# A change to a kernel

A Trainium2 kernel in raw Bass. Each change is traced through the code before it is run; then its result is given, and at the end why.

## The inputs

From the reference program:

~~~python
D_MODEL = 1024
BATCH = 1
SEQ = 256
DEPTH = 2
N_HEADS = 16
N_KV_GROUPS = 2
HEADS_PER_GROUP = N_HEADS // N_KV_GROUPS
HEAD_DIM = 64
N_KV_PARTS = 6
N_BRANCH = 3
L_CMP = 32
STRIDE_CMP = 16
L_SLC = 64
N_SEL = 16
WINDOW = 512
Q_CHUNK = 64
CONV_WIDTH = 31
FFN_HIDDEN = -(-(8 * D_MODEL) // (3 * 256)) * 256
EPS = 1e-6
NEG = -1e30
FORCE = 1e9
DEPTH_2 = 1
N_MEM = 256
D_MIX = D_MODEL
ML_HEADS = 4
ML_DH = D_MIX // 2 // ML_HEADS
ML_W = ML_HEADS * ML_DH
ML_CHUNK = 64
CONV_W = 4
FX_HEADS = 8
FX_DH = (D_MIX - ML_W) // FX_HEADS
FX_W = FX_HEADS * FX_DH
Q_BLOCK = 128
X_HEADS = 4
X_DH = D_MODEL // X_HEADS
D_FF = 4 * D_MODEL
IN_SIZES = (2 * ML_W, ML_W, ML_W, ML_HEADS, ML_HEADS, FX_W, FX_W, FX_W, FX_HEADS)
IN_COLS = 4 * ML_W + 2 * ML_HEADS + 3 * FX_W + FX_HEADS
_drawn_inputs = setup_inputs
def setup_inputs(seed=0):
    out = dict(first_inputs(seed))
    for name, value in second_inputs(seed + 1).items():
        if name != "x":
            out[name + "_2"] = value
    return out
def setup_inputs(seed=0):
    import zlib
    import numpy as np
    out = dict(_drawn_inputs(seed))
    spreads = {}
    factors = {'a_ln_b': 3.12,
     'cmp_pos_k': 8.0,
     'b_norm': 4.921,
     'ml_conv_b_2': 8.0,
     'ml_b_i_2': 64.0,
     'ml_b_f_2': 34.936,
     'fx_b_f_2': 26.168,
     'ln_x_2': 5.077,
     'ln_mem_2': 3.583}
    for name, (base, spread) in spreads.items():
        noise = np.random.default_rng([zlib.crc32(name.encode()), seed]).standard_normal(out[name].shape)
        drawn = base * np.exp(spread * noise) if base else spread * noise
        out[name] = __import__('jax').numpy.asarray(drawn.astype(out[name].dtype))
    for name, factor in factors.items():
        out[name] = (out[name] * factor).astype(out[name].dtype)
    return out
~~~

## The kernel

This version passes the check below. Parts that the changes do not touch are left out, as marked.

~~~python
from contextlib import ExitStack
import concourse.bass as bass
from concourse import mybir
F32 = mybir.dt.float32
F32R = mybir.dt.float32r
ACT = mybir.ActivationFunctionType
ALU = mybir.AluOpType
AX = mybir.AxisListType
P = 128
S, D = 256, 1024
TT = S // P
KT = D // P
# ... lines 13 to 24 left out
RAWS, SPLITS = 4, 3
SLOT = 2048
# ... lines 27 to 33 left out
CONV, FFN0, NSA, FFN1, MEM, MID, IN2, CROSS, FF, LAST = range(10)
def build_kernel(nc, a, out):
# ... lines 36 to 41 left out
    with ctx:
# ... lines 43 to 46 left out
        def sem(name):
            return ctx.enter_context(nc.semaphore(name))
        raw = [sb(f"raw{i}", [P, SLOT]) for i in range(RAWS)]
        split_slot = [halves(f"split{i}", [P, SLOT]) for i in range(SPLITS)]
        h = sb("h", [P, TT, D])
        scaled = sb("scaled", [P, TT, D])
        xn_both = sb("xn", [P, 2, KT, S], F32R)
        xn = xn_both[:, 0, :, :], xn_both[:, 1, :, :]
# ... lines 55 to 57 left out
        PAD = TAPS - 1
# ... lines 59 to 102 left out
        bank = [ctx.enter_context(nc.psum_tensor(f"bank{i}", [P, 512], F32)) for i in range(8)]
        def weights_of(i):
            return pt[:, i % 4, :] if i % 4 < 2 else scaled[:, i % 4 - 2, :]
# ... lines 106 to 115 left out
        taps = vf[0:TAPS + TAPS2, 0:D]
# ... lines 117 to 123 left out
        SQUARES = [slice(2, 5), slice(0, 2), slice(5, 7), slice(7, 8)]
        tile_sum = softf[:, 0:S]
        LAST_BANK = [5, 6]
        FIRST_BANK = [[0, 7], [1, 6]]
# ... lines 128 to 145 left out
        row = scaled[0:FXH, :, :].rearrange("p a b -> p (a b)").rearrange("p (r t) -> p r t", t=S)
# ... lines 147 to 154 left out
        NSA_PIECES = [slice(0, 128), slice(128, 256), slice(288, 544), slice(544, 800)]
# ... lines 156 to 162 left out
        raw_loaded = [sem(f"raw_loaded{i}") for i in range(RAWS)]
        split_hi = sem("split_hi")
        split_lo = sem("split_lo")
        slots_used = sem("slots_used")
        x_loaded = [sem("x_loaded0"), sem("x_loaded1")]
        vecs_loaded = sem("vecs_loaded")
        taps_loaded = sem("taps_loaded")
        pos_loaded = sem("pos_loaded")
        vecs_loaded_pool = sem("vecs_loaded_pool")
        small_loaded = sem("small_loaded")
# ... lines 173 to 178 stand in the diff
        conv_link = sem("conv_link")
        quad_set = sem("quad_set")
        quad_taps_turned = sem("quad_taps_turned")
# ... lines 182 to 206 left out
        xn_ready = sem("xn_ready")
# ... lines 208 to 211 left out
        up_done = sem("up_done")
        gate_act = sem("gate_act")
        first_tile = sem("first_tile")
        x_scaled = sem("x_scaled")
        vecs_loaded_late = sem("vecs_loaded_late")
# ... lines 217 to 288 left out
        chunks, chunk_of, freed, is_split, used_cols = [], {}, [], [], []
        def chunk(stage, parts, by=None, to_split=True, cols=SLOT):
            chunk_of.setdefault(stage, []).append(len(chunks))
            used_cols.append(cols)
            chunks.append(parts)
            freed.append(by or (slots_used, 1 + sum(sm is slots_used for sm, _ in freed)))
            is_split.append(to_split)
        def kn(s, n, k=KT):
            return s[:, 0:k * n].rearrange("p (k n) -> p k n", n=n)
        def by_rows(w):
            return w.rearrange("(k p) n -> p k n", p=P)
        def wide(stage, w, start, width, by=None):
            chunk(stage, [(lambda s: kn(s, width), by_rows(w)[:, :, start:start + width])], by,
                  cols=KT * width)
        def pair(stage, w, start, other, by):
            chunk(stage, [(lambda s, b=b: kn(s, 256)[:, :, P * b:P * b + P], by_rows(w)[:, :, c:c + P])
                          for b, c in enumerate((start, other))], by)
        def half_rows(stage, w, start, by):
            for k in range(2):
                chunk(stage, [(lambda s: kn(s, 512, 4), by_rows(w)[:, 4 * k:4 * k + 4, start:start + 512])],
                      by if k else None)
        def tall(stage, w, k, acc, tiles):
            chunk(stage, [(lambda s: kn(s, D, 2), by_rows(w)[:, k:k + 2, :])],
                  (acc_done, acc) if k + 2 == tiles else None)
        def residual(stage, w, acc):
            for c in range(2):
                half_rows(stage, w, 512 * c, (acc_done, acc + 2 * c + 2))
# ... lines 316 to 326 stand in the diff
        residual("pw2", a["a_pw2_w"][0], 0)
        def ffn_chunks(which, acc):
            stage, w, down = f"ffn{which}", a["ffn_w_in"][which], a["ffn_w_out"][which]
            for g in range(FC + 1):
                if g < FC:
                    for ft in (2 * g, 2 * g + 1):
                        pair(stage + "_in", w, P * ft, F + P * ft, (up_done, UP0[stage] + ft + 1))
# ... lines 334 to 339 left out
        def phi_chunk(b, name):
            chunk("phi", [(lambda s, q=q: s[DH * q:DH * q + DH, 0:16 * DH].rearrange("p (m e) -> p m e", e=DH),
# ... lines 342 to 345 left out
        wide("gates", a["b_w_in"][0], D, 48, (q_done, 1))
# ... lines 347 to 360 left out
        chunk("rows", [(lambda s, n=n, m=m: kn(s, ROWS)[:, :, 32 * n:32 * n + m], by_rows(w_in2)[:, :, c0:c0 + m])
                       for n, (c0, m) in enumerate(((2048, 32), (2052, 32), (3592, 8)))], (in2_done, 12), cols=KT * ROWS)
        for c in range(4):
            wide("xkv_k", a["w_xkv_2"][0], 256 * c, 256, (xkv_done, c + 1))
        for c in range(2):
            half_rows("xkv_v", a["w_xkv_2"][0], D + 512 * c, (xkv_done, 4 + 2 * c + 2))
# ... lines 367 to 370 left out
        for g in range(17):
            if g < 16:
                wide("ff_in", a["w_ff1_2"][0], 256 * g, 256, (up_done, UP0["ff"] + g + 1))
# ... lines 374 to 377 left out
        def loads_through(c):
            return 16 * sum(len(chunks[i]) for i in range(c % RAWS, c + 1, RAWS))
        def lo_count(c):
            return split_lo, nth[c] + 1
        def splitter(emit):
            at = [0]
            def through(c):
                while at[0] <= min(c, len(chunks) - 1):
                    if is_split[at[0]]:
                        emit(at[0], nth[at[0]])
                    at[0] += 1
# ... lines 389 to 393 left out
        turning = [CONV, FFN0, NSA, FFN1, IN2, MEM, CROSS, FF]
        gains = {CONV: [("a_norm", 0)], FFN0: [("ffn_norm", 0)], NSA: [("kv_norm", 0), ("b_norm", 0)],
                 FFN1: [("ffn_norm", 8)], IN2: [("ln1_2", 0)], MEM: [("ln_mem_2", 0)],
                 CROSS: [("ln_x_2", 0)], FF: [("ln2_2", 0)]}
        xn_before, n = {}, 0
        for k in turning:
            xn_before[k] = n
# ... lines 401 to 420 left out
        def tok(t):
            return slice(P * t, P * t + P)
        block = ctx.enter_context(nc.Block())
        vec_loads, tap_loads, pos_loads = [], [], []
        for name, rows in VECS:
            s = a[name]
            vec_loads.append((vecs[col[name]:col[name] + rows, :],
                              s.rearrange("(k p) -> k p", p=P) if len(s.shape) == 1 else
                              s.rearrange("a (k p) -> (a k) p", p=P)))
        for rows in (slice(0, 16), slice(16, TAPS)):
            tap_loads.append((taps[rows, :], a["a_dw_w"][0][rows, :]))
        tap_loads.append((taps[TAPS:TAPS + TAPS2, :], a["ml_conv_w_2"][0]))
# ... lines 433 to 439 stand in the diff
            for t in range(TT):
                sp.dma_start(h[:, t, :], a["x"][0].rearrange("(t p) n -> p t n", p=P)[:, t, :]
                             ).then_inc(x_loaded[t], 16)
            def shifted_copies(ft):
                n = CONV_PE.index(ft)
                slot = n % RING
                sp.wait_ge(u_stored[n], 16)
                if n == 0:
                    sp.wait_ge(quad_set, RING)
                if n >= RING:
                    sp.wait_ge(quad_done, n - RING + 1)
                for g in range(NQ):
                    w = SPAN - (g == NQ - 1)
                    sp.dma_start(quad_u[QUAD * g:QUAD * g + QUAD, slot, :, 0:w],
# ... lines 454 to 456 left out
            for c, parts in enumerate(chunks):
                for ft in conv_at.get(c, []):
                    shifted_copies(ft)
                if c == max(conv_at):
                    sp.wait_ge(quad_loaded[(len(CONV_PE) - 1) % RING], 16 * NQ * (len(CONV_PE) // RING))
                if c >= RAWS:
                    last = c - RAWS
                    if is_split[last]:
# ... lines 465 to 470 stand in the diff
                sp.wait_ge(out_ready, t + 1)
                sp.dma_start(out[0].rearrange("(t p) n -> p t n", p=P)[:, t, :],
                             scaled[:, t, :]).then_inc(out_stored, 16)
            sp.wait_ge(out_stored, 32)
        @block.gpsimd
        def _(pool):
            nc.gpsimd.memset(ident[:, :], 0.0).then_inc(pool_step, 1)
            nc.gpsimd.memset(nhalf[:, :], -0.5).then_inc(pool_step, 1)
            nc.gpsimd.memset(eps_col[:, :], EPS).then_inc(pool_step, 1)
# ... lines 480 to 488 stand in the diff
                    c = TT * k + t
                    pool.wait_ge(ss_ready, c + 1)
# ... lines 491 to 495 left out
            nc.gpsimd.memset(mean_w[:, :], 1.0 / D).then_inc(pool_step, 1)
# ... lines 497 to 549 left out
            for k in (CROSS, FF, LAST):
                root(k)
        @block.scalar
# ... lines 553 to 561 stand in the diff
                n = used_cols[c]
                nc.scalar.activation(split_slot[m % SPLITS][0][:, 0:n], raw[c % RAWS][:, 0:n],
                                     ACT.Copy).then_inc(split_hi, 1)
            through = splitter(split)
            def square(k, src, t, ready):
                sc.wait_ge(*ready)
                nc.scalar.activation(scaled[:, t, :], src[:, t, :], ACT.Square, scale=D ** -0.5,
# ... lines 569 to 571 left out
            def diagonals_of(k):
# ... lines 573 to 576 left out
                for t in range(TT):
# ... lines 578 to 583 left out
                    nc.scalar.activation(root_diag[:, t, :], ident[:, :], ACT.Copy,
                                         scale=scale).then_inc(root_diag_ready, 1)
            def take_hi(k, which=0, ns=range(4)):
                name, off = gains[k][which]
                for n in ns:
                    if which == 0:
                        sc.wait_ge(turned, 4 * turning.index(k) + n + 1)
                    if k == MEM:
                        sc.wait_ge(*((rows_read, n + 1) if n < 3 else (in2_done, 12)))
                    for kt in (2 * n, 2 * n + 1):
# ... lines 594 to 599 stand in the diff
                through(last + (2 if k in (NSA, IN2) else 1))
                take_hi(k, ns=(0, 1))
                through(last + 2)
# ... lines 603 to 606 left out
            for t in range(TT):
                square(CONV, h, t, (x_loaded[t], 16))
                sc.wait_ge(ss_ready, TT * CONV + t + 1)
                nc.scalar.activation(msq[:, TT * CONV + t:TT * CONV + t + 1], ssq[:, TT * CONV + t:TT * CONV + t + 1],
                                     ACT.Sqrt, bias=eps_col[:, :]).then_inc(first_root, 1)
            for dst, src in tap_loads:
                sc.dma_start(dst, src).then_inc(taps_loaded, 16)
            through(0)
            sc.wait_ge(pre_copied, 1)
            take_hi(CONV, ns=(0, 1))
            through(1)
            take_hi(CONV, ns=(2, 3))
            for dst, src in pos_loads:
                sc.dma_start(dst, src).then_inc(pos_loaded, 16)
# ... lines 621 to 630 left out
            def small_loads():
                for b, name in enumerate(("phi_k_w2", "phi_v_w2")):
                    sc.dma_start(phi2[:, b, :], a[name]).then_inc(small_loaded, 16)
                sc.dma_start(gain_row[:, :], a["a_pw2_b"].broadcast_to([P, D])).then_inc(bias_loaded, 16)
# ... lines 635 to 638 left out
            for ft in range(KT):
# ... lines 640 to 644 left out
                sc.wait_ge(up_done, ft + 1)
                if ft >= 4:
                    sc.wait_ge(glu_done, ft - 3)
                nc.scalar.activation(softf[:, S * (ft % 4):S * (ft % 4) + S],
                                     bank[FIRST_BANK[ft][1] if ft < 2 else ft % 4][:, S:2 * S], ACT.Sigmoid,
# ... lines 650 to 671 left out
            for t in range(TT):
                for ft in range(KT):
# ... lines 674 to 680 left out
                    if first or ft % 2:
                        part = (slice(None), slice(ft if first else ft - 1, ft + 1), tok(t))
                        sc.wait_ge(silu_ready, n + 1)
                        nc.scalar.activation(xn[0][part], v[part], ACT.Copy).then_inc(silu_hi, 1)
            def ffn_act(which, between=None):
                stage = f"ffn{which}"
                def copy_gate(ft):
                    b = slice(S * (ft % 4), S * (ft % 4) + S)
                    sc.wait_ge(first_tile, WIDE0[stage] // 2 + ft + 1)
                    nc.scalar.activation(softf[:, b], bank[2 * (ft % 2)][:, 0:S], ACT.Copy).then_inc(half_copied, 1)
                def copy_up(ft):
                    b = slice(S * (ft % 4), S * (ft % 4) + S)
                    sc.wait_ge(up_done, UP0[stage] + ft + 1)
                    if ft >= 4:
                        sc.wait_ge(ffa_ready, FT * which + ft - 3)
                    nc.scalar.activation(ptf[:, b], bank[2 * (ft % 2) + 1][:, 0:S], ACT.Copy).then_inc(half_copied, 1)
                def silu(ft):
                    b = slice(S * (ft % 4), S * (ft % 4) + S)
                    sc.wait_ge(gate_scaled, FT * which + ft + 1)
                    nc.scalar.activation(softf[:, b], softf[:, b], ACT.Silu).then_inc(gate_act, 1)
                def hidden_hi(ft):
                    b = slice(S * (ft % 4), S * (ft % 4) + S)
# ... lines 703 to 705 left out
                    nc.scalar.activation(ffa[0][:, ft % 4, :], ptf[:, b], ACT.Copy).then_inc(ffa_hi, 1)
# ... lines 707 to 737 left out
            through(chunk_of["gates"][0])
            def cmp_exps(g):
# ... lines 740 to 748 stand in the diff
            sc.wait_ge(phi_done, 2)
            nc.scalar.activation(hid[:, 0, :], bank[7][0:DH, 0:2 * NCMP], ACT.Silu)
# ... lines 751 to 757 left out
            for b in range(4):
# ... lines 759 to 769 left out
                if b == 0:
                    sc.wait_ge(phi_done, 3)
                    for e in range(2):
                        d = slice(DH * e, DH * e + DH)
                        nc.scalar.activation(cmp_k[d, :, e, 0:NCMP], bank[7][d, 64:64 + GROUPS * NCMP]
                                             .rearrange("p (g n) -> p g n", g=GROUPS), ACT.Copy)
                    nc.scalar.activation(cmp_v[:, :, :], bank[7][:, S:2 * S].rearrange("p (g c) -> p g c", g=GROUPS),
                                         ACT.Copy).then_inc(kv_act, 1)
            def nsa_evac(i):
# ... lines 779 to 782 left out
                if i in CMP_TURN:
                    nc.scalar.activation(cmp_t[:, CMP_TURN.index(i), P:S], bank[5][:, 384:512], ACT.Copy)
                if i % 2 == 0:
                    nc.scalar.activation(dst[:, 0:384], bank[4][:, 0:384], ACT.Copy).then_inc(pt_first, 1)
                nc.scalar.activation(dst[:, 384:768], bank[5][:, 0:384], ACT.Copy).then_inc(pt_second, 1)
            def out_hi(pv, dst, src):
                sc.wait_ge(pv_done, pv)
                nc.scalar.activation(dst, src, ACT.Copy).then_inc(o_hi, 1)
            nsa_exp(2)
            for p in range(HEADS // 2):
# ... lines 793 to 797 left out
                if p:
                    out_hi(2 * p, xn[0][:, p - 1, :], bank[6 + (p - 1) % 2][:, 0:S])
# ... lines 800 to 804 left out
            out_hi(HEADS, xn[0][:, HEADS // 2 - 1, :], bank[7][:, 0:S])
# ... lines 806 to 809 left out
            sc.dma_start(gain_row[:, :], a["final_norm"].rearrange("(a n) -> a n", a=1)
                         .broadcast_to([P, D])).then_inc(gains_loaded, 16)
# ... lines 812 to 821 left out
            sc.dma_start(gain_row[:, :], a["ln_f_2"].rearrange("(a n) -> a n", a=1)
                         .broadcast_to([P, D])).then_inc(last_gain_loaded, 16)
# ... lines 824 to 844 left out
            def memory_evac(b):
# ... lines 846 to 848 left out
                nc.scalar.activation(dst, bank[XKV_BANK[b]][:, :], ACT.Copy).then_inc(xkv_act, 1)
# ... lines 850 to 875 left out
            def fx_evac(i):
# ... lines 877 to 882 left out
                nc.scalar.activation(fx_weights(i), bank[6 + i % 2][:, 0:3 * P],
                                     ACT.Copy).then_inc(pt_second, 1)
# ... lines 885 to 887 left out
            for i in range(FXH):
                fx_evac(i)
                if i == FXH - 1:
                    for t in range(TT):
                        sc.wait_ge(ml_turned, t + 1)
                        nc.scalar.activation(xn[0][:, 0:MLH, tok(t)], bank[2 * t][:, :].rearrange("p (h c) -> p h c", h=MLH),
                                             ACT.Copy).then_inc(o_hi, 1)
# ... lines 895 to 915 left out
            for b in range(4):
# ... lines 917 to 921 left out
                if b == 0:
                    nc.scalar.activation(qTf[:, 0:S], bank[0][:, 0:S], ACT.Copy)
                    x = nc.scalar.activation(qTf[:, S:2 * S], bank[7][:, S:2 * S], ACT.Copy)
                else:
                    x = nc.scalar.activation(qTf[:, 512 * b:512 * b + 512], bank[b][:, :], ACT.Copy)
                x.then_inc(q_ready, 1)
            def x_evac(i):
# ... lines 929 to 932 left out
                nc.scalar.activation(pt[:, i % 2, 0:512], bank[6 + i % 2][:, :], ACT.Copy).then_inc(pt_second, 1)
            def x_out_hi(i):
                out_hi(HEADS + FXH + i + 1, xn[0][:, 2 * i:2 * i + 2, :].rearrange("p f t -> p (f t)"), bank[i][:, :])
# ... lines 936 to 943 left out
            for g in range(D_FF // S):
                through(chunk_of["ff_in"][g] + 2)
                n = UP0["ff"] + g
                for j in range(2):
# ... lines 948 to 950 left out
                    else:
                        sc.wait_ge(up_done, n + 1)
                    nc.scalar.activation(softf[:, at:at + S], bank[2 * (g % 2) + j][:, 0:S], ACT.Copy).then_inc(half_copied, 1)
# ... lines 954 to 956 left out
                nc.scalar.activation(ffa[0][:, 2 * (g % 2):2 * (g % 2) + 2, :].rearrange("p f t -> p (f t)"),
                                     ptf[:, 512 * (g % 4):512 * (g % 4) + 512], ACT.Copy).then_inc(ffa_hi, 1)
# ... lines 959 to 962 left out
        def _(ve):
# ... lines 964 to 966 left out
                x.then_inc(dve_link, 1)
                ve.wait_ge(dve_link, links[0])
# ... lines 969 to 974 stand in the diff
            through = splitter(split)
# ... lines 976 to 988 stand in the diff
                part, acc = h[:, t, 512 * c:512 * c + 512], bank[acc_bank(k, t, c)][:, :]
                if scale is None:
                    x = nc.vector.tensor_tensor(part, part, acc, ALU.add)
# ... lines 992 to 1023 left out
            def by_rows_r(dst, src, f):
                return nc.vector.tensor_tensor(dst, src, rows_r.unsqueeze(1).broadcast_to([P, f, S]), ALU.mult)
# ... lines 1026 to 1029 left out
            for t in range(TT):
                ve.wait_ge(first_root, t + 1)
                nc.vector.reciprocal(rstd[:, TT * CONV + t:TT * CONV + t + 1],
                                     msq[:, TT * CONV + t:TT * CONV + t + 1]).then_inc(rstd_ready, 1)
                ve.wait_ge(rstd_ready, TT * CONV + t + 1)
                nc.vector.tensor_scalar(scaled[:, t, :], h[:, t, :], rstd[:, TT * CONV + t:TT * CONV + t + 1], None,
                                        ALU.mult).then_inc(x_scaled, 1)
# ... lines 1037 to 1040 left out
            take(CONV, ns=(0, 1))
            through(1)
            take(CONV, ns=(2, 3))
# ... lines 1044 to 1059 left out
            for g in range(NQ):
                q = slice(QUAD * g, QUAD * g + QUAD)
# ... lines 1062 to 1086 left out
            for j in range(TAPS):
# ... lines 1088 to 1100 left out
                for ft in CONV_DVE:
                    tap, dst, src = tapT[:, ft, j:j + 1], v[:, ft, :], u[:, ft, j:j + S]
# ... lines 1103 to 1162 left out
            def silu_low(g, t):
                tiles = [slice(2 * g, 2 * g + 2)] if g or t else [slice(0, 1), slice(1, 2)]
                for fts in tiles:
                    part = (slice(None), fts, tok(t))
                    ve.wait_ge(silu_hi, NORMED[t][fts.stop - 1])
                    less_hi(xn[1][part], v[part], xn[0][part]).then_inc(silu_lo, 1)
# ... lines 1169 to 1190 left out
            def add_bias(c):
                ve.wait_ge(bias_loaded, 16)
                for t in range(TT):
                    part = slice(512 * c, 512 * c + 512)
# ... lines 1195 to 1202 left out
            def glu(which, between=None):
                stage = f"ffn{which}"
                def columns(ft):
                    return slice(S * (ft % 4), S * (ft % 4) + S)
# ... lines 1207 to 1214 left out
                def hidden(ft):
# ... lines 1216 to 1221 left out
                    ve.wait_ge(ffa_hi, FT * which + ft + 1)
                    less_hi(ffa[1][:, ft % 4, :], ptf[:, b], ffa[0][:, ft % 4, :]).then_inc(ffa_ready, 1)
                for ft in range(FT):
# ... lines 1225 to 1229 left out
                    if ft == 1:
                        copy_rows((FFN0, FFN1)[which])
# ... lines 1232 to 1249 left out
            for b in range(2):
                for q in range(2):
                    for g in range(GROUPS):
                        half = slice(DH * g, DH * g + DH)
                        kv = kvs[half, b, :].rearrange("p (n m q) -> p q m n", q=2, m=8)[:, q]
                        pos_q = posT[half, b, :].rearrange("p (m q) -> p q m", q=2)[:, q]
                        for part in range(2):
                            ms = slice(8 * part, 8 * part + 8)
# ... lines 1258 to 1266 stand in the diff
                    nc.vector.tensor_tensor(k2[DH * half:DH * half + DH, g, :, :],
                                            bank[5][part, :].rearrange("p (b k) -> p b k", b=2),
# ... lines 1269 to 1287 left out
            def nsa_shift(i):
# ... lines 1289 to 1292 left out
                for n, piece in enumerate(NSA_PIECES):
                    t, branch = n // 2, n % 2
                    if t == 0:
                        src, bias = bank[i % 2][:, piece], biases[:, i, 0:P]
                    else:
                        src, bias = bank[2 + i % 2][:, S * branch:S * branch + S], biases[:, i, P:3 * P]
                    x = nc.vector.tensor_tensor_reduce(out=scores_of(i)[:, piece], in0=src, in1=bias,
# ... lines 1300 to 1321 left out
            def nsa_out(ft):
                ve.wait_ge(o_hi, ft + 1)
                less_hi(xn[1][:, ft, :], bank[6 + ft % 2][:, 0:S], xn[0][:, ft, :]).then_inc(o_ready, 1)
# ... lines 1325 to 1392 left out
            for group in range(2):
# ... lines 1394 to 1404 left out
                for j in range(TAPS2):
                    for f in range(4):
                        ft = 4 * group + f
                        src = u[:, ft, PAD - TAPS2 + 1 + j:PAD - TAPS2 + 1 + j + S]
# ... lines 1409 to 1484 left out
            less_hi(row[:, 3, :], row[:, 0, :], term[0:FXH, :]).then_inc(term_part, 1)
# ... lines 1486 to 1542 left out
            def fx_out(j):
                ve.wait_ge(o_hi, HEADS // 2 + j + 1 + (TT if j == FXH // 2 - 1 else 0))
                less_hi(ffa[1][:, j, :], bank[1 + 2 * (j % 2)][:, 0:S], ffa[0][:, j, :]).then_inc(o_ready, 1)
# ... lines 1546 to 1574 left out
            for i in range(FXH):
# ... lines 1576 to 1586 left out
                if i == FXH - 1:
                    for t in range(TT):
                        ve.wait_ge(o_hi, HEADS // 2 + FXH // 2 + t)
                        less_hi(xn[1][:, 0:MLH, tok(t)], bank[2 * t][:, :].rearrange("p (h c) -> p h c", h=MLH),
                                xn[0][:, 0:MLH, tok(t)]).then_inc(ml_ready, 1)
# ... lines 1592 to 1612 left out
            def x_out(i):
                ve.wait_ge(o_hi, HEADS // 2 + FXH // 2 + TT + i + 1)
                less_hi(xn[1][:, 2 * i:2 * i + 2, :].rearrange("p f t -> p (f t)"), bank[i][:, :],
                        xn[0][:, 2 * i:2 * i + 2, :].rearrange("p f t -> p (f t)")).then_inc(o_ready, 1)
# ... lines 1617 to 1657 left out
        def _(te):
            mm = nc.tensor.matmul
            turn_of = [0]
            def weights(stage, n, k, unsplit=False):
                c = chunk_of[stage][n]
                assert c == turn_of[0]
                turn_of[0] += 1
                if not is_split[c]:
                    te.wait_ge(raw_loaded[c % RAWS], loads_through(c))
                    return c, raw[c % RAWS]
                te.wait_ge(*lo_count(c))
                return c, [kn(s, used_cols[c] // k, k) for s in split_slot[nth[c] % SPLITS]]
            def used(c, x):
                x.then_inc(freed[c][0], 1)
            def mm3(dst, left, right, start, stop):
                mm(dst, left[0], right[0], start=start, stop=False)
                mm(dst, left[0], right[1], start=False, stop=False)
                return mm(dst, left[1], right[0], start=False, stop=stop)
            def part(pair, *index):
                return [x[index] for x in pair]
            ALL = slice(None)
# ... lines 1679 to 1699 left out
            def first_pair(k, stage, b):
                c, w = weights(stage, 0, KT)
                for half in range(2):
                    for j in range(2):
                        for kt in range(4 * half, 4 * half + 4):
                            if j == 0 and kt % 2 == 0:
                                te.wait_ge(xn_ready, xn_before[k] + kt // 2 + 1)
# ... lines 1707 to 1711 left out
            def features(dst, w, c0, ready=None):
                for kt in range(KT):
                    if ready is not None and kt % 2 == 0:
                        te.wait_ge(xn_ready, ready + kt // 2 + 1)
# ... lines 1716 to 1718 left out
            def both_halves(b, w, c0, kts=range(KT), ready=None):
                whole = bank[b][:, :].rearrange("p (e t) -> p e t", e=2)
                for kt in kts:
                    if ready is not None and kt % 2 == 0:
                        te.wait_ge(xn_ready, ready + kt // 2 + 1)
                    hi, lo = part(w, ALL, kt, slice(c0, c0 + P))
# ... lines 1725 to 1731 left out
            def wide_pair(stage, n, b, before=None):
                c, w = weights(stage, n, KT)
# ... lines 1734 to 1737 left out
            def first_wide_pair(k, stage):
                c, w = weights(stage, 0, KT)
                both_halves(0, w, 0, range(4), xn_before[k])
                turn_half(k, 1)
                both_halves(1, w, P, range(4))
                both_halves(0, w, 0, range(4, KT), xn_before[k]).then_inc(first_tile, 1)
                used(c, both_halves(1, w, P, range(4, KT)))
            def tokens(dst, w, cols, t, k0=0, k1=KT, ready=None, left=None):
                for kt in range(k0, k1):
                    if ready:
                        te.wait_ge(*ready(kt))
                    x = mm3(dst, part(left, ALL, kt - k0, tok(t)) if left else part(xn, ALL, kt, tok(t)),
                            part(w, ALL, kt - k0, cols),
                            kt == 0, kt == KT - 1)
                return x
            def feature_pair(stage, n, b, before=None, ready=None):
                c, w = weights(stage, n, KT)
# ... lines 1755 to 1759 left out
            def by_token(stage, n, b0, b1, each=None):
                for half in range(2):
                    c, w = weights(stage, n + half, 4)
                    for t, b in enumerate((b0, b1)):
                        x = tokens(bank[b][:, :], w, ALL, t, 4 * half, 4 * half + 4)
# ... lines 1765 to 1768 left out
            def first_quarter(t, c, w, k0=0, k1=4):
                te.wait_ge(shifted, HEADS)
                x = tokens(bank[acc_bank(FFN1, t, 0)][:, :], part(w, ALL, slice(k0, k1), ALL), ALL, t, k0, k1,
                           ready=lambda kt: (o_ready, kt + 1))
                if t and k1 == 4:
                    used(c, x)
            def residual_product(stage, following, ready=None, heads_in=None):
                for col_half in range(2):
                    for half in range(2):
                        if stage == "b_out" and col_half == half == 0:
                            continue
                        c, w = weights(stage, 2 * col_half + half, 4)
                        for t in range(TT):
                            dst = bank[acc_bank(following, t, col_half)][:, :]
                            x = tokens(dst, w, ALL, t, 4 * half, 4 * half + 4,
# ... lines 1784 to 1791 left out
            def down(stage, g, count, ready, following):
                c, w = weights(stage, g, 2)
                te.wait_ge(ffa_ready, ready)
                for t, half in ends(added.get(following, LAST)):
                    if following and 2 * g + 2 == count and t == half == 1:
                        turn_half(following, 0)
                    for q in range(2):
                        kt = 2 * g + q
                        x = mm3(bank[4 + 2 * t + half][:, :], part(ffa, ALL, kt % 4, tok(t)),
                                part(w, ALL, q, slice(512 * half, 512 * half + 512)),
                                kt == 0, kt == count - 1)
                    if kt == count - 1:
                        x.then_inc(acc_done, 1)
                if 2 * g + 2 < count:
# ... lines 1806 to 1812 stand in the diff
                for t in range(TT):
                    if t and between:
                        between()
                    te.wait_ge(ready, t + 1)
                    for kt in range(KT):
                        x = nc.tensor.transpose(bank[kt // 2][:, S * (kt % 2) + P * t:S * (kt % 2) + P * t + P],
                                                src[:, t, P * kt:P * kt + P], ident[:, :])
# ... lines 1820 to 1827 stand in the diff
                for k in range(KT):
                    x = nc.tensor.transpose(bank[5][:, m * k:m * k + m], taps[:, P * k:P * k + P], ident[0:m, 0:m])
                x.then_inc(pre_turned, 1)
# ... lines 1831 to 1840 left out
                               ident[:, QUAD * q:QUAD * q + QUAD], tapT[:, :, g:g + 4 * ROUNDS:4],
                               start=True, stop=True)
                x.then_inc(quad_taps_turned, 1)
# ... lines 1844 to 1864 stand in the diff
            turn_quads()
            def conv(n):
                slot = n % RING
# ... lines 1868 to 1923 left out
            keep_awake(3, 22)
            def conv_product():
                parts = [weights("pw2", 0, 4)]
                for t in range(TT):
                    for half in range(2):
                        if len(parts) == half:
                            parts.append(weights("pw2", half, 4))
                        c, w = parts[half]
                        for q in range(4):
                            kt = 4 * half + q
                            te.wait_ge(silu_lo, NORMED[t][kt])
                            x = mm3(bank[acc_bank(FFN0, t, 0)][:, :], part(xn, ALL, kt, tok(t)), part(w, ALL, q, ALL),
# ... lines 1936 to 2000 left out
            for kt in range(KT):
                if kt % 2 == 0:
                    te.wait_ge(xn_ready, xn_before[NSA] + 4 + kt // 2 + 1)
# ... lines 2004 to 2306 left out
~~~

## The check

Each version is built for the chip and then run in the instruction-level simulator with its race detector on. The run must end, and the outputs must be finite and agree with the reference within bounds. A version can fail by a data race, a semaphore race, a deadlock, NaN or inf, wrong values, a read of memory that it has not written, or a refusal by the build. The simulator fills memory that was never written with NaN and refuses most reads of bytes that still belong to an earlier tile.

## Change 1, to the kernel above

~~~diff
--- before.py
+++ after.py
@@ -173,6 +173,11 @@
         mem_loaded = sem("mem_loaded")
         gains_loaded = sem("gains_loaded")
         last_gain_loaded = sem("last_gain_loaded")
+        first_loaded = sem("first_loaded")
+        first_hi = sem("first_hi")
+        first_lo = sem("first_lo")
+        first_xn_hi = sem("first_xn_hi")
+        first_xn = sem("first_xn")
         xn_hi = sem("xn_hi")
         ffa_hi = sem("ffa_hi")
         ffa_ready = sem("ffa_ready")
@@ -316,11 +321,14 @@
         EARLY = range(3, FT - 2, 2)
         UP0 = {"pw1": 0, "ffn0": KT, "ffn1": KT + FT, "ff": KT + 2 * FT}
         WIDE0 = {"ffn0": 0, "ffn1": 2 * FT, "ff": 4 * FT}
+        def first_part(c, k0, k1):
+            return [(lambda s, b=b: kn(s, 256, 4)[:, k0 % 4:k0 % 4 + k1 - k0, P * b:P * b + P],
+                     by_rows(a["a_pw1_w"][0])[:, k0:k1, D * b + P * c:D * b + P * c + P]) for b in range(2)]
         for c in range(2):
             for k in range(2):
-                chunk("pw1_first", [(lambda s, b=b: kn(s, 256, 4)[:, :, P * b:P * b + P],
-                                     by_rows(a["a_pw1_w"][0])[:, 4 * k:4 * k + 4, D * b + P * c:D * b + P * c + P])
-                                    for b in range(2)], (up_done, c + 1) if k else None, cols=1024)
+                chunk("pw1_first", first_part(c, 4 * k + (2 if c == k == 0 else 0), 4 * k + 4),
+                      (up_done, c + 1) if k else None, cols=1024)
+        FIRST = 512
         for c in range(2, KT):
             pair("pw1", a["a_pw1_w"][0], P * c, D + P * c, (up_done, c + 1))
         pw1_chunks = chunk_of["pw1_first"][1::2] + chunk_of["pw1"]
@@ -433,7 +441,7 @@
         for b, name in enumerate(("cmp_pos_k", "cmp_pos_v")):
             for g in range(2):
                 pos_loads.append((pos[:, P * b + DH * g:P * b + DH * g + DH], a[name]))
-        pool_loads, act_loads = vec_loads[0:3], vec_loads[3:]
+        first_loads, act_loads = vec_loads[0:3], vec_loads[3:]
         FIRST_VECS = sum(rows for _, rows in VECS[0:3])
         @block.sync
         def _(sp):
@@ -465,6 +473,9 @@
                         sp.wait_ge(*lo_count(last))
                     else:
                         sp.wait_ge(*freed[last])
+                if c == 0:
+                    for place, src in first_part(0, 0, 2):
+                        sp.dma_start(place(raw[0]), src).then_inc(first_loaded, 16)
                 for place, src in parts:
                     sp.dma_start(place(raw[c % RAWS]), src).then_inc(raw_loaded[c % RAWS], 16)
             for t in range(TT):
@@ -480,9 +491,7 @@
             pool.wait_ge(pool_step, 3)
             nc.gpsimd.affine_select(out=ident[:, :], in_=ident[:, :], compare_op=ALU.not_equal, fill=1.0,
                                     base=0, pattern=[[-1, P]], channel_multiplier=1).then_inc(consts_built, 1)
-            for dst, src in pool_loads:
-                pool.dma_start(dst, src).then_inc(vecs_loaded_pool, 16)
-            for dst, src in act_loads[5:]:
+            for dst, src in act_loads[2:]:
                 pool.dma_start(dst, src).then_inc(vecs_loaded_late, 16)
             def root(k):
                 for t in range(TT):
@@ -553,9 +562,18 @@
         def _(sc):
             sc.wait_ge(pool_step, 3)
             nc.scalar.activation(msq[:, 19:20], eps_col[:, :], ACT.Sqrt)
-            for dst, src in act_loads[0:5]:
+            for dst, src in first_loads:
+                sc.dma_start(dst, src).then_inc(vecs_loaded_pool, 16)
+            for dst, src in act_loads[0:2]:
                 sc.dma_start(dst, src).then_inc(vecs_loaded, 16)
             def split(c, m):
+                if c == 0:
+                    sc.wait_ge(first_loaded, 32)
+                    nc.scalar.activation(split_slot[0][0][:, 0:FIRST], raw[0][:, 0:FIRST], ACT.Copy).then_inc(first_hi, 1)
+                    sc.wait_ge(raw_loaded[0], loads_through(0))
+                    nc.scalar.activation(split_slot[0][0][:, FIRST:2 * FIRST], raw[0][:, FIRST:2 * FIRST],
+                                         ACT.Copy).then_inc(split_hi, 1)
+                    return
                 sc.wait_ge(raw_loaded[c % RAWS], loads_through(c))
                 if m >= SPLITS:
                     sc.wait_ge(*freed[of_split[m - SPLITS]])
@@ -594,6 +612,8 @@
                         g = col[name] + off + kt
                         x = nc.scalar.activation(xn[0][:, kt, :], bank[n][:, S * (kt % 2):S * (kt % 2) + S], ACT.Copy,
                                                  scale=vecT[:, g:g + 1])
+                        if k == CONV and kt == 0:
+                            x.then_inc(first_xn_hi, 1)
                     x.then_inc(xn_hi, 1)
             def boundary(k):
                 last = last_before(added[k])
@@ -740,9 +760,9 @@
                 sc.wait_ge(cmp_shifted, g + 1)
                 part = cmp_s[:, :, P * g:P * g + P]
                 nc.scalar.activation(part, part, ACT.Exp, scale=DH ** -0.5).then_inc(cmp_exp, 1)
-            through(chunk_of["q"][0])
             sc.wait_ge(kv_done, 3)
             take_hi(NSA, 1)
+            through(chunk_of["q"][0])
             sc.wait_ge(q_done, 1)
             nc.scalar.activation(gates_f, bank[4][0:48, 0:S], ACT.Copy).then_inc(gates_copied, 1)
             through(chunk_of["q"][1])
@@ -969,6 +989,14 @@
             def less_hi(dst, src, hi):
                 return nc.vector.tensor_tensor(dst, src, hi.bitcast(F32), ALU.subtract)
             def split(c, m):
+                if c == 0:
+                    hi, lo = split_slot[0]
+                    ve.wait_ge(first_hi, 1)
+                    less_hi(lo[:, 0:FIRST], raw[0][:, 0:FIRST], hi[:, 0:FIRST]).then_inc(first_lo, 1)
+                    ve.wait_ge(split_hi, 1)
+                    less_hi(lo[:, FIRST:2 * FIRST], raw[0][:, FIRST:2 * FIRST],
+                            hi[:, FIRST:2 * FIRST]).then_inc(split_lo, 1)
+                    return
                 ve.wait_ge(split_hi, m + 1)
                 n, (hi, lo) = used_cols[c], split_slot[m % SPLITS]
                 less_hi(lo[:, 0:n], raw[c % RAWS][:, 0:n], hi[:, 0:n]).then_inc(split_lo, 1)
@@ -976,13 +1004,20 @@
             def take(k, which=0, ns=range(4)):
                 name, off = gains[k][which]
                 for n in ns:
-                    ve.wait_ge(xn_hi, xn_before[k] + 4 * which + n + 1)
+                    if k == CONV and n == 0:
+                        ve.wait_ge(first_xn_hi, 1)
+                    else:
+                        ve.wait_ge(xn_hi, xn_before[k] + 4 * which + n + 1)
                     for kt in (2 * n, 2 * n + 1):
+                        if k == CONV and kt == 1:
+                            ve.wait_ge(xn_hi, 1)
                         g = col[name] + off + kt
                         x = nc.vector.scalar_tensor_tensor(
                             out=xn[1][:, kt, :], in0=bank[n][:, S * (kt % 2):S * (kt % 2) + S],
                             scalar=vecT[:, g:g + 1], in1=xn[0][:, kt, :].bitcast(F32),
                             op0=ALU.mult, op1=ALU.subtract)
+                        if k == CONV and kt == 0:
+                            x.then_inc(first_xn, 1)
                     x.then_inc(xn_ready, 1)
             def add(k, t, c, scale=None):
                 ve.wait_ge(acc_done, 4 * residuals.index(k) + ends(k).index((t, c)) + 1)
@@ -1258,9 +1293,9 @@
                             nc.vector.tensor_tensor(window[DH * q:DH * q + DH, b, ms, g, :], kv[:, :, part:part + NCMP],
                                                     pos_q[:, ms].unsqueeze(2).broadcast_to([DH, 8, NCMP]),
                                                     ALU.add).then_inc(window_ready, 1)
-            through(chunk_of["q"][0])
             ve.wait_ge(kv_done, 3)
             take(NSA, 1)
+            through(chunk_of["q"][0])
             for half in range(2):
                 for g in range(GROUPS):
                     part = slice(DH * g, DH * g + DH)
@@ -1806,7 +1841,7 @@
                     used(c, x)
             te.wait_ge(consts_built, 1)
             def turn_first_vecs():
-                te.wait_ge(vecs_loaded_pool, 16 * len(pool_loads))
+                te.wait_ge(vecs_loaded_pool, 16 * len(first_loads))
                 nc.tensor.transpose(bank[4][:, 0:FIRST_VECS], vecs[0:FIRST_VECS, :],
                                     ident[0:FIRST_VECS, 0:FIRST_VECS]).then_inc(pre_turned, 1)
             def turn_rows(src, ready, between=None):
@@ -1820,8 +1855,8 @@
                         if t == TT - 1 and kt % 2:
                             x.then_inc(turned, 1)
             def turn_taps():
-                te.wait_ge(vecs_loaded, 16 * 5)
-                te.wait_ge(vecs_loaded_late, 16 * len(act_loads[5:]))
+                te.wait_ge(vecs_loaded, 16 * 2)
+                te.wait_ge(vecs_loaded_late, 16 * len(act_loads[2:]))
                 nc.tensor.transpose(bank[4][:, 0:P], vecs, ident[:, :])
                 te.wait_ge(taps_loaded, 16 * len(tap_loads))
                 m = TAPS + TAPS2
@@ -1844,21 +1879,35 @@
             def keep_awake(b, count):
                 for _ in range(count):
                     nc.tensor.transpose(bank[b][:, 0:P], ident[:, :], ident[:, :])
-            def turn_vecs_awake():
-                keep_awake(6, 3)
-                turn_first_vecs()
-            keep_awake(6, 28)
-            turn_rows(scaled, x_scaled, turn_vecs_awake)
-            keep_awake(6, 11)
+            keep_awake(6, 14)
+            turn_first_vecs()
+            keep_awake(6, 10)
+            turn_rows(scaled, x_scaled, lambda: keep_awake(6, 4))
+            keep_awake(6, 8)
+            def first_tile_part(ft, j, kt, w):
+                return mm3(bank[FIRST_BANK[ft][j]][:, S * j:S * j + S], part(w, ALL, kt % 4, slice(P * j, P * j + P)),
+                           part(xn, ALL, kt, ALL), kt == 0, kt == KT - 1)
             for ft in range(2):
                 for half in range(2):
-                    c, w = weights("pw1_first", 2 * ft + half, 4)
-                    for j in range(2):
-                        for kt in range(4 * half, 4 * half + 4):
-                            if ft == 0 and j == 0 and kt % 2 == 0:
+                    if ft == half == 0:
+                        te.wait_ge(first_lo, 1)
+                        w = [kn(s, 256, 4) for s in split_slot[0]]
+                        for kt in range(4):
+                            if kt == 0:
+                                te.wait_ge(first_xn, 1)
+                            else:
                                 te.wait_ge(xn_ready, xn_before[CONV] + kt // 2 + 1)
-                            x = mm3(bank[FIRST_BANK[ft][j]][:, S * j:S * j + S], part(w, ALL, kt % 4, slice(P * j, P * j + P)),
-                                    part(xn, ALL, kt, ALL), kt == 0, kt == KT - 1)
+                            if kt == 2:
+                                c, w = weights("pw1_first", 0, 4)
+                            for j in range(2):
+                                x = first_tile_part(ft, j, kt, w)
+                    else:
+                        c, w = weights("pw1_first", 2 * ft + half, 4)
+                        for j in range(2):
+                            for kt in range(4 * half, 4 * half + 4):
+                                if ft == 0 and j == 0 and kt % 2 == 0:
+                                    te.wait_ge(xn_ready, xn_before[CONV] + kt // 2 + 1)
+                                x = first_tile_part(ft, j, kt, w)
                     used(c, x)
                 if ft == 0:
                     turn_taps()
~~~

### Trace

1. Hunks in diff order.
   - Five semaphores are added: `first_loaded`, `first_hi`, `first_lo`, `first_xn_hi`, `first_xn`.
   - `pw1_first` is rebuilt through `first_part`. Chunk 0 now lists only k-tiles 2..3, and `FIRST = 512`.
   - `pool_loads` becomes `first_loads`.
   - SP gains two DMAs into raw slot 0, incrementing `first_loaded`.
   - Pool issues `act_loads[2:]`; ACT issues `first_loads` and `act_loads[0:2]`.
   - ACT `split` and DVE `split` do chunk 0 in two halves.
   - ACT `take_hi` and DVE `take` signal k-tile 0 of CONV separately.
   - ACT and DVE each move `through(chunk_of["q"][0])` after the second NSA take.
   - PE changes its vector-wait counts, its `keep_awake` counts, and the first product into banks 0 and 7.

2. Chunk 0 addresses. `first_part(0, 0, 2)` writes `kn(s, 256, 4)[:, 0:2, ...]` from rows k 0:2, for b = 0, 1, which is columns 0..511 of raw slot 0. The chunk's own part is `first_part(0, 2, 4)`, place 2:4, columns 512..1023. For c=0, k=1 the range is 4..8, place 0:4. For c=1, k=0 it is 0..4. Both are whole, as before. Shapes are [128, 2, 128] on both sides. Every byte of columns 0..1023 has one writer, and the split point 512 matches.

3. Load semaphores. Two early DMAs add 16 each, and ACT waits `first_loaded, 32`, the full total. `loads_through(0)` is 16*2 = 32 with two parts left in chunk 0, so the later wait on `raw_loaded[0]` is also a full total. The Trainium skill's DMA page says only the full count means all data landed; both waits meet that.

4. Can the two-part split leave lo or hi stale? ACT writes hi 0:512 and raises `first_hi`, then hi 512:1024 and raises `split_hi` to 1. DVE waits `first_hi, 1` for the first half and `split_hi, 1` for the second, then raises `first_lo` and `split_lo`. PE takes k-tiles 0, 1 after `first_lo` and calls `weights("pw1_first", 0, 4)`, which waits `split_lo`, at kt == 2. Numbering stays m+1, since `split_hi` and `split_lo` each rise once for chunk 0. `turn_of` still meets chunk 0 first. No fault here.

5. Vector loads. PE waits `vecs_loaded_pool, 16 * len(first_loads)`, with all three loads now on ACT. `vecs_loaded` gets 2*16 and is awaited at `16 * 2`; `vecs_loaded_late` gets `len(act_loads[2:])` loads and is awaited at that number. Totals match. `turn_first_vecs` now precedes `turn_rows`; ACT has issued its loads before its splits and squares, so PE does not wait on something behind itself.

6. NSA swap. ACT does `take_hi(NSA, 1)` and then splits q chunk 0; DVE does `take(NSA, 1)` and then its half. With `which == 1` there is no `turned` wait, and `kv_done` is waited first on both. Could `kv_done` need q chunk 0? The gates chunk was already split by ACT's `through(chunk_of["gates"][0])`; the PE lines in between are left out, but the names give kv before q. DVE's take depends on ACT's take, which now comes earlier on ACT. No cycle appears in the printed lines.

7. The CONV take by k-tile. ACT's n=0 trip reads `bank[0][:, 0:256]` for kt=0 and raises `first_xn_hi`, then reads `bank[0][:, 256:512]` for kt=1 and raises `xn_hi`. The two increments are on different instructions. DVE waits `first_xn_hi, 1`, reads `bank[0][:, 0:256]` and raises `first_xn`; it then waits `xn_hi, 1`, reads `bank[0][:, 256:512]` and raises `xn_ready`. The values count correctly: PE's kt=1 waits `xn_ready` 1, and kt=2, 3 wait 2.

8. Does the early signal also cover the PSUM bank? `turn_rows` put the transposes in `bank[kt // 2]` with columns `S * (kt % 2)`, so k-tiles 0 and 1 share bank 0. `FIRST_BANK` is `[[0, 7], [1, 6]]`, so `first_tile_part(0, 0, 0, w)` writes `bank[0][:, 0:256]`, and j=1 writes `bank[7][:, 256:512]`. The product's output therefore lands in the bank that still holds the source of k-tile 1.

9. The old order: at ft=0, j=0, kt=0, PE waited `xn_ready, xn_before[CONV] + 1`. That value is raised by DVE's kt=1 instruction, after both readers had finished with bank 0. The new order: kt=0 waits only `first_lo, 1` and `first_xn, 1`. `first_xn` is raised by DVE's kt=0 instruction. Bytes 0:256 are free by then: ACT read them before `first_xn_hi`, and DVE before `first_xn`. The kt=1 reads of columns 256:512 are not finished.

10. Could another wait order them? DVE's kt=1 read follows `first_xn` and waits only for `xn_hi`; nothing in it waits for PE. PE's three matmuls for j=0, kt=0 wait for nothing raised by DVE's kt=1 instruction or by ACT's kt=1 instruction. The `xn_ready` wait stands at kt=1, after those matmuls. `first_lo` concerns only the weights. `turned` and `pre_copied` are earlier. So the PE writes and the DVE read of bank 0, both on partitions 0..127, are unordered, and they are launched by the same event.

11. Is a different column range enough? The Trainium skill's PSUM page says two engines on one bank and quadrant at once raise a collision, disjoint columns included, and that guarding must be by bank × quadrant. So disjoint halves do not help. The same page counts reads against reads, and ACT's kt=1 read of bank 0 can also overlap DVE's kt=0 read, since DVE now starts at `first_xn_hi` rather than `xn_hi`. The previous code let neither pair overlap.

12. Remaining places. The SBUF halves of split slot 0 and of `xn` are disjoint between PE reads and ACT or DVE writes. Bank 7 has no early reader among the lines shown, and `keep_awake` stays in bank 6. Operands keep legal shapes.

13. Forecast: the counts and addresses hold, but the early first matmul into bank 0 runs while DVE is due to read k-tile 1 from the same bank, with no semaphore between them. That is a PSUM bank conflict, expected on ordinary timing right at the first product. It comes before any effect on values.

Verdict before the run: it fails with a data race (chance of passing: 14 in 100).

### Result

The version failed with a data race.

~~~text
PsumBankConflict: PSUM bank conflict (core 0): DVE READ(bank0) and the earlier Activation READ(bank0) both use PSUM bank 0, partitions 0-31, and nothing orders them: the earlier instruction is Activation instruction #17 and engine DVE is only synchronized with Activation instructions through #16.
Prior Instruction I-723 : ACT Activation out=[dt.float32r@xn_set+256:[[4096, 128], [1, 256]]] in=[dt.float32@bank0_set+256:[[512, 128], [1, 256]], 0, dt.float32@vecT_set+1:[[128, 128], [1, 1]], 0] func=ActivationFunctionType.Copy  update:S[xn_hi]++1
Current Instruction I-2354 : DVE TensorScalarPtr wait:S[first_xn_hi]>=1 out=[dt.float32r@xn_set+2048:[[4096, 128], [1, 256]]] in=[dt.float32@bank0_set:[[512, 128], [1, 256]], dt.float32@vecT_set:[[128, 128], [1, 1]], dt.float32@xn_set:[[4096, 128], [1, 256]]] op0=AluOpType.mult reverse0=False op1=AluOpType.subtract reverse1=False apply_transpose=False is_tensor_scalar_addr=False is_scalar_tensor_tensor=True is_tensor_tensor_scan=False negate_second_output=False  update:S[first_xn]++1
~~~

## Trying a fix

Step 11 found this pair: I-2354, DVE's k-tile 0 read released by `first_xn_hi`, against I-723, ACT instruction #17, the k-tile 1 read, in bank 0. Steps 8 to 10 found the PE write behind `first_xn`. Both waits must cover the whole bank: `xn_hi`, then `xn_ready`.

~~~diff
--- before.py
+++ after.py
@@ -177,6 +177,4 @@
         first_hi = sem("first_hi")
         first_lo = sem("first_lo")
-        first_xn_hi = sem("first_xn_hi")
-        first_xn = sem("first_xn")
         xn_hi = sem("xn_hi")
         ffa_hi = sem("ffa_hi")
@@ -613,6 +611,4 @@
                         x = nc.scalar.activation(xn[0][:, kt, :], bank[n][:, S * (kt % 2):S * (kt % 2) + S], ACT.Copy,
                                                  scale=vecT[:, g:g + 1])
-                        if k == CONV and kt == 0:
-                            x.then_inc(first_xn_hi, 1)
                     x.then_inc(xn_hi, 1)
             def boundary(k):
@@ -1005,11 +1001,6 @@
                 name, off = gains[k][which]
                 for n in ns:
-                    if k == CONV and n == 0:
-                        ve.wait_ge(first_xn_hi, 1)
-                    else:
-                        ve.wait_ge(xn_hi, xn_before[k] + 4 * which + n + 1)
+                    ve.wait_ge(xn_hi, xn_before[k] + 4 * which + n + 1)
                     for kt in (2 * n, 2 * n + 1):
-                        if k == CONV and kt == 1:
-                            ve.wait_ge(xn_hi, 1)
                         g = col[name] + off + kt
                         x = nc.vector.scalar_tensor_tensor(
@@ -1017,6 +1008,4 @@
                             scalar=vecT[:, g:g + 1], in1=xn[0][:, kt, :].bitcast(F32),
                             op0=ALU.mult, op1=ALU.subtract)
-                        if k == CONV and kt == 0:
-                            x.then_inc(first_xn, 1)
                     x.then_inc(xn_ready, 1)
             def add(k, t, c, scale=None):
@@ -1894,8 +1883,5 @@
                         w = [kn(s, 256, 4) for s in split_slot[0]]
                         for kt in range(4):
-                            if kt == 0:
-                                te.wait_ge(first_xn, 1)
-                            else:
-                                te.wait_ge(xn_ready, xn_before[CONV] + kt // 2 + 1)
+                            te.wait_ge(xn_ready, xn_before[CONV] + kt // 2 + 1)
                             if kt == 2:
                                 c, w = weights("pw1_first", 0, 4)
~~~

DVE now starts on bank 0 after both ACT reads, and PE writes it after both DVE reads, so each pair is ordered. No count changes, since `xn_hi` and `xn_ready` still rise once per bank. The half-wise weight split, the moved loads and the NSA swap stay. The remaining risk is a fault that this one hid: bank 7 written earlier than before, or the swap meeting a left-out line. That weighs little. Chance of passing: 87 in 100.

The patched version passed the check.

The run confirms the patch for the simulator; the patched version was not run on a chip. It cures the fault: both early signals are gone and the bank-wide waits are back. It gives up the overlap inside bank 0, that is the k-tile 0 signalling of the change. The split of chunk 0, the moved vector loads and the NSA swap stay, though no run tested them alone. The printed lines show no other place with this slip.

## Why change 1 failed

By the Trainium skill's PSUM page, two engines may not touch one bank and quadrant at once, reads against reads and disjoint columns included. Before the change, `xn_hi` and `xn_ready`, each raised by the second k-tile's instruction, kept VectorE and then PE out of bank 0.

A chip would likely go wrong too. That page's measurements show overlapping ScalarE and VectorE reads of one bank and quadrant raising `PSUM_COLLISION`, with mostly wrong data. This kernel was not run on one.

The trace in hindsight. Steps 8 to 11 decided it, and their finding holds. Only the end of step 10 is wrong: one event does not launch both accesses, since PE's write waits for `first_xn` and VectorE's kt=1 read waits for `xn_hi`. The two are still unordered. The reported pair is the one that step 11 gives at its end. Step 13 put another pair first, PE's write against VectorE's kt=1 read, and so placed the failure at the first product; the run stopped earlier, at VectorE's kt=0 read. PE's pair is also unordered in the failing code, was not reached by the run, and is ordered in the patched version.

Step 6 rested on left-out PE lines and on names for `kv_done`. The patched version keeps the NSA swap, the split of chunk 0 and the moved vector loads, so the doubts of steps 2 to 6 are settled for the simulator.

To carry over. When a signal is moved from the end of a group of PSUM reads to its first read, check whether the remaining reads use the same bank and quadrant: each other engine that the early signal lets into that bank and quadrant must be ordered before or after them, whichever columns it touches and even if it only reads.
